# Folding the position-axis DFT with cosine/sine symmetry, so that one 128-column table serves both parts, with a new recombination stage between PSUM and the hi/lo split

A Trainium2 kernel in raw Bass, reviewed for correctness before it was run.

## The reference

~~~python
import jax, jax.numpy as jnp
from jax import lax
import numpy as np
D_MODEL = 2048
BATCH = 1
SEQ = 128
DEPTH = 1
DEC_BATCH = 1
DEC_SEQ = 128
PAST_LEN = 128
GRID_W = 64
NA_HEADS = 8
HEAD_DIM = 128
NA_WIDTH = NA_HEADS * HEAD_DIM
FOURIER_GROUPS = 4
FOURIER_GROUP_DIM = 256
FOURIER_WIDTH = FOURIER_GROUPS * FOURIER_GROUP_DIM
WIN_ROWS_MAX = 8
WIN_COLS = 16
N_GROUPS = 4
EXPERTS_PER_GROUP = 4
N_EXPERTS = N_GROUPS * EXPERTS_PER_GROUP
TOP_K_FINE = 2
EXPERT_HIDDEN = 512
N_MOD = 6
IN_WIDTH = FOURIER_WIDTH + 3 * NA_WIDTH + 2 * D_MODEL
Q_BLOCK = 128
EPS = 1e-6
NEG_INF = -1e30
kernel_name = "hybrid_fnet_natten_hmoe_diffusion_step"
def _rmsnorm(x, g):
    xf = x.astype(jnp.float32)
    y = xf * lax.rsqrt(jnp.mean(xf * xf, axis=-1, keepdims=True) + EPS)
    return (y * g.astype(jnp.float32)).astype(x.dtype)
def _adaln(cvec, w_ada, b_ada):
    mod = jax.nn.silu(cvec) @ w_ada + b_ada
    return jnp.split(mod, N_MOD, axis=-1)
def _modulate(x, g, shift, scale):
    return _rmsnorm(x, g) * (1 + scale) + shift
def _project(h, w_in, b_in):
    b, n, _ = h.shape
    p = h @ w_in + b_in
    o = 0
    u_f = p[..., o:o + FOURIER_WIDTH]; o += FOURIER_WIDTH
    q = p[..., o:o + NA_WIDTH].reshape(b, n, NA_HEADS, HEAD_DIM); o += NA_WIDTH
    k = p[..., o:o + NA_WIDTH].reshape(b, n, NA_HEADS, HEAD_DIM); o += NA_WIDTH
    v = p[..., o:o + NA_WIDTH].reshape(b, n, NA_HEADS, HEAD_DIM); o += NA_WIDTH
    g_a = p[..., o:o + D_MODEL]; o += D_MODEL
    g_b = p[..., o:o + D_MODEL]
    return u_f, q, k, v, g_a, g_b
def _fourier_mix(u):
    b, n, _ = u.shape
    ug = u.reshape(b, n, FOURIER_GROUPS, FOURIER_GROUP_DIM).astype(jnp.float32)
    f = jnp.fft.fft2(ug, axes=(1, 3), norm="ortho").real
    return f.reshape(b, n, FOURIER_WIDTH).astype(u.dtype)
def _ctx_self_attention(q, k, v):
    b, l, h, d = q.shape
    nb = l // Q_BLOCK
    scale = HEAD_DIM ** -0.5
    qb = q.reshape(b, nb, Q_BLOCK, h, d).transpose(1, 0, 2, 3, 4)
    def blk(qi):
        s = jnp.einsum('bqhd,bkhd->bhqk', qi, k).astype(jnp.float32) * scale
        p = jax.nn.softmax(s, axis=-1).astype(v.dtype)
        return jnp.einsum('bhqk,bkhd->bqhd', p, v)
    o = lax.map(blk, qb)
    return o.transpose(1, 0, 2, 3, 4).reshape(b, l, h * d)
def _latent_na(q, k, v, k_ctx, v_ctx, rpb):
    b, n, h, d = q.shape
    rows = n // GRID_W
    kh = min(WIN_ROWS_MAX, rows)
    scale = HEAD_DIM ** -0.5
    qg = q.reshape(b, rows, GRID_W, h, d)
    kg = k.reshape(b, rows, GRID_W, h, d)
    vg = v.reshape(b, rows, GRID_W, h, d)
    col = np.arange(GRID_W)
    col_start = np.clip(col - WIN_COLS // 2, 0, GRID_W - WIN_COLS)
    col_ok = (col[None, :] >= col_start[:, None]) & (col[None, :] < col_start[:, None] + WIN_COLS)
    dc_idx = np.clip(col[None, :] - col[:, None] + WIN_COLS - 1, 0, 2 * WIN_COLS - 2)
    mask = jnp.asarray(np.broadcast_to(col_ok[:, None, :], (GRID_W, kh, GRID_W)).reshape(GRID_W, kh * GRID_W))
    def row_block(args):
        r, q_r = args
        start = jnp.clip(r - kh // 2, 0, rows - kh)
        k_r = lax.dynamic_slice_in_dim(kg, start, kh, axis=1).reshape(b, kh * GRID_W, h, d)
        v_r = lax.dynamic_slice_in_dim(vg, start, kh, axis=1).reshape(b, kh * GRID_W, h, d)
        dr_idx = start + jnp.arange(kh) - r + WIN_ROWS_MAX - 1
        bias = rpb[:, dr_idx][:, :, dc_idx]
        bias = bias.transpose(0, 2, 1, 3).reshape(h, GRID_W, kh * GRID_W).astype(jnp.float32)
        s_nb = jnp.einsum('bqhd,bkhd->bhqk', q_r, k_r).astype(jnp.float32) * scale + bias
        s_nb = jnp.where(mask, s_nb, NEG_INF)
        s_cx = jnp.einsum('bqhd,bchd->bhqc', q_r, k_ctx).astype(jnp.float32) * scale
        p = jax.nn.softmax(jnp.concatenate([s_nb, s_cx], axis=-1), axis=-1).astype(v.dtype)
        nk = kh * GRID_W
        return (jnp.einsum('bhqk,bkhd->bqhd', p[..., :nk], v_r)
                + jnp.einsum('bhqc,bchd->bqhd', p[..., nk:], v_ctx))
    o = lax.map(row_block, (jnp.arange(rows), qg.transpose(1, 0, 2, 3, 4)))
    return o.transpose(1, 0, 2, 3, 4).reshape(b, n, h * d)
def _merge(u_f, na_out, g_a, g_b, w_fourier, w_na_o, w_out):
    a = _fourier_mix(u_f) @ w_fourier
    bb = na_out @ w_na_o
    merged = jax.nn.sigmoid(g_a) * a + jax.nn.sigmoid(g_b) * bb
    return merged @ w_out
def _hier_moe(h, w_rg, b_rg, w_re, b_re, w_g, w_u, w_d):
    shp = h.shape
    t = h.reshape(-1, D_MODEL)
    lg = (t @ w_rg + b_rg).astype(jnp.float32)
    pg = jax.nn.softmax(lg, axis=-1)
    gsel = jnp.argmax(lg, axis=-1)
    p_sel = jnp.take_along_axis(pg, gsel[:, None], axis=1)
    lf = (t @ w_re + b_re).astype(jnp.float32).reshape(-1, N_GROUPS, EXPERTS_PER_GROUP)
    lf_sel = jnp.take_along_axis(lf, gsel[:, None, None], axis=1)[:, 0]
    tv, ti = lax.top_k(lf_sel, TOP_K_FINE)
    wf = jax.nn.softmax(tv, axis=-1) * p_sel
    eid = gsel[:, None] * EXPERTS_PER_GROUP + ti
    comb = jnp.sum(jax.nn.one_hot(eid, N_EXPERTS, dtype=jnp.float32) * wf[..., None], axis=1).astype(h.dtype)
    y = jnp.zeros_like(t)
    for e in range(N_EXPERTS):
        hid = jax.nn.silu(t @ w_g[e]) * (t @ w_u[e])
        y = y + comb[:, e:e + 1] * (hid @ w_d[e])
    return y.reshape(shp)
def setup_inputs(seed: int = 0) -> dict:
    key = jax.random.key(seed)
    ks = jax.random.split(key, 24)
    f32 = jnp.float32
    def nrm(k, shape, scale):
        return jax.random.normal(k, shape, f32) * scale
    cache_shape = (DEC_BATCH, DEPTH, PAST_LEN, NA_HEADS, HEAD_DIM)
    return {
        "x_prompt": nrm(ks[0], (BATCH, SEQ, D_MODEL), 1.0),
        "x_sample": nrm(ks[1], (DEC_BATCH, DEC_SEQ, D_MODEL), 1.0),
        "cache_k_ctx": nrm(ks[2], cache_shape, 1.0),
        "cache_v_ctx": nrm(ks[3], cache_shape, 1.0),
        "c": nrm(ks[4], (DEC_BATCH, D_MODEL), 1.0),
        "c_ctx": nrm(ks[5], (D_MODEL,), 1.0),
        "norm1_g": 1.0 + nrm(ks[6], (DEPTH, D_MODEL), 0.02),
        "norm2_g": 1.0 + nrm(ks[7], (DEPTH, D_MODEL), 0.02),
        "w_ada": nrm(ks[8], (DEPTH, D_MODEL, N_MOD * D_MODEL), 0.5 * D_MODEL ** -0.5),
        "b_ada": nrm(ks[9], (DEPTH, N_MOD * D_MODEL), 0.01),
        "w_in": nrm(ks[10], (DEPTH, D_MODEL, IN_WIDTH), D_MODEL ** -0.5),
        "b_in": nrm(ks[11], (DEPTH, IN_WIDTH), 0.01),
        "w_fourier": nrm(ks[12], (DEPTH, FOURIER_WIDTH, D_MODEL), FOURIER_WIDTH ** -0.5),
        "w_na_o": nrm(ks[13], (DEPTH, NA_WIDTH, D_MODEL), NA_WIDTH ** -0.5),
        "rpb": nrm(ks[14], (DEPTH, NA_HEADS, 2 * WIN_ROWS_MAX - 1, 2 * WIN_COLS - 1), 0.02),
        "w_out": nrm(ks[15], (DEPTH, D_MODEL, D_MODEL), D_MODEL ** -0.5),
        "w_router_group": nrm(ks[16], (DEPTH, D_MODEL, N_GROUPS), D_MODEL ** -0.5),
        "b_router_group": nrm(ks[17], (DEPTH, N_GROUPS), 0.01),
        "w_router_expert": nrm(ks[18], (DEPTH, D_MODEL, N_EXPERTS), D_MODEL ** -0.5),
        "b_router_expert": nrm(ks[19], (DEPTH, N_EXPERTS), 0.01),
        "w_exp_gate": nrm(ks[20], (DEPTH, N_EXPERTS, D_MODEL, EXPERT_HIDDEN), D_MODEL ** -0.5),
        "w_exp_up": nrm(ks[21], (DEPTH, N_EXPERTS, D_MODEL, EXPERT_HIDDEN), D_MODEL ** -0.5),
        "w_exp_down": nrm(ks[22], (DEPTH, N_EXPERTS, EXPERT_HIDDEN, D_MODEL), EXPERT_HIDDEN ** -0.5),
        "final_norm_g": 1.0 + nrm(ks[23], (D_MODEL,), 0.02),
    }
def reference(x_prompt, x_sample, cache_k_ctx, cache_v_ctx, c, c_ctx,
              norm1_g, norm2_g, w_ada, b_ada, w_in, b_in, w_fourier, w_na_o, rpb, w_out,
              w_router_group, b_router_group, w_router_expert, b_router_expert,
              w_exp_gate, w_exp_up, w_exp_down, final_norm_g):
    xp = x_prompt
    xs = x_sample
    k_list = []
    v_list = []
    for l in range(DEPTH):
        sh1c, sc1c, ga1c, sh2c, sc2c, ga2c = _adaln(c_ctx, w_ada[l], b_ada[l])
        mods = _adaln(c, w_ada[l], b_ada[l])
        sh1s, sc1s, ga1s, sh2s, sc2s, ga2s = [m[:, None, :] for m in mods]
        h = _modulate(xp, norm1_g[l], sh1c, sc1c)
        u_f, q, k, v, g_a, g_b = _project(h, w_in[l], b_in[l])
        k_list.append(k)
        v_list.append(v)
        na = _ctx_self_attention(q, k, v)
        xp = xp + ga1c * _merge(u_f, na, g_a, g_b, w_fourier[l], w_na_o[l], w_out[l])
        h2 = _modulate(xp, norm2_g[l], sh2c, sc2c)
        xp = xp + ga2c * _hier_moe(h2, w_router_group[l], b_router_group[l], w_router_expert[l],
                                   b_router_expert[l], w_exp_gate[l], w_exp_up[l], w_exp_down[l])
        h = _modulate(xs, norm1_g[l], sh1s, sc1s)
        u_f, q, k, v, g_a, g_b = _project(h, w_in[l], b_in[l])
        na = _latent_na(q, k, v, cache_k_ctx[:, l], cache_v_ctx[:, l], rpb[l])
        xs = xs + ga1s * _merge(u_f, na, g_a, g_b, w_fourier[l], w_na_o[l], w_out[l])
        h2 = _modulate(xs, norm2_g[l], sh2s, sc2s)
        xs = xs + ga2s * _hier_moe(h2, w_router_group[l], b_router_group[l], w_router_expert[l],
                                   b_router_expert[l], w_exp_gate[l], w_exp_up[l], w_exp_down[l])
    y_prompt = _rmsnorm(xp, final_norm_g)
    y_sample = _rmsnorm(xs, final_norm_g)
    new_k_ctx = jnp.stack(k_list, axis=1)
    new_v_ctx = jnp.stack(v_list, axis=1)
    return (y_prompt, y_sample, new_k_ctx, new_v_ctx)
_drawn_inputs = setup_inputs
def setup_inputs(seed=0):
    import zlib
    import numpy as np
    out = dict(_drawn_inputs(seed))
    spreads = {}
    factors = {'cache_k_ctx': 2.994,
     'norm1_g': 2.919,
     'norm2_g': 6.919,
     'b_ada': 4.295,
     'b_in': 6.191,
     'rpb': 8.0,
     'b_router_group': 8.0,
     'b_router_expert': 8.0,
     'final_norm_g': 2.877}
    for name, (base, spread) in spreads.items():
        noise = np.random.default_rng([zlib.crc32(name.encode()), seed]).standard_normal(out[name].shape)
        drawn = base * np.exp(spread * noise) if base else spread * noise
        out[name] = __import__('jax').numpy.asarray(drawn.astype(out[name].dtype))
    for name, factor in factors.items():
        out[name] = (out[name] * factor).astype(out[name].dtype)
    return out
~~~

## The kernel before

This version passed the check below.

Parts that the change does not touch are left out, as marked.

~~~python
from contextlib import ExitStack
import numpy as np
import concourse.bass as bass
from concourse import mybir
ALU = mybir.AluOpType
ACT = mybir.ActivationFunctionType
F32 = mybir.dt.float32
F32R = mybir.dt.float32r
X = mybir.AxisListType.X
P = 128
TOK = 128
NS = 2
D = 2048
KD = D // P
COL = 512
HEADS, HD = 8, 128
NA = HEADS * HD
FW, FG, FGD = 1024, 4, 256
KF = FW // P
GRID_W, ROWS, WIN = 64, 2, 16
NG, EPG, NE, EH = 4, 4, 16, 512
KE = EH // P
SCALE = float(HD) ** -0.5
EPS = 1e-6
LOAD_K, UNIT_K = 4, 2
RAW, AHEAD = 4, 4
ARAW = 4
MRAW = 11
SCRATCH = 4096
CHUNK_UNITS = KD // UNIT_K
ONE = 1
C_ID = 0
C_DFTN = C_ID + P
C_DFTC = C_DFTN + 2 * TOK
C_MASK = C_DFTC + 2 * 2 * FGD
C_SEL = C_MASK + TOK
C_SELM = C_SEL + 4 * NS
C_SELB = C_SELM + 2 * NS
C_LOW = C_SELB + (NS + 1) * P
C_ALL = C_LOW + 1
R_BEFORE = 0
R_ONES = R_BEFORE + TOK
R_SLOT = R_ONES + TOK
R_RANK = R_SLOT + 64
R_LIMIT = R_RANK + 2 * EPG * EPG
R_CAPS = R_LIMIT + NG + NE
R_ALL = R_CAPS + 3
GFIN_ROW = NS + 1
CAP, PAIR = 64, 2
PAIRS = NE // PAIR
def shape_constants():
    c = np.zeros((P, C_ALL), np.float64)
    c[:, C_ID:C_ID + P] = np.eye(P)
    n = np.arange(TOK)
    ang = 2 * np.pi * (np.outer(n, n) % TOK) / TOK
    c[:, C_DFTN:C_DFTN + TOK] = np.cos(ang) / np.sqrt(TOK)
    c[:, C_DFTN + TOK:C_DFTC] = np.sin(ang) / np.sqrt(TOK)
    m = np.arange(FGD)
    ang = 2 * np.pi * (np.outer(m, m) % FGD) / FGD
    both = np.stack([np.cos(ang), -np.sin(ang)], 1) / np.sqrt(FGD)
    c[:, C_DFTC:C_MASK] = both.reshape(2, P, 2, FGD).transpose(1, 0, 2, 3).reshape(P, -1)
    col = np.arange(GRID_W)
    start = np.clip(col - WIN // 2, 0, GRID_W - WIN)
    ok = (col[None, :] >= start[:, None]) & (col[None, :] < start[:, None] + WIN)
    c[:, C_MASK:C_SEL] = np.where(np.tile(ok, (ROWS, ROWS)), 0.0, -1e30)
    for j in range(4):
        for s in range(NS):
            c[32 * j + s, C_SEL + j * NS + s] = 1.0
            c[32 * j + s, C_SELM + j // 2 * NS + s] = 1.0
            for row in (s, NS, 16 + s, 16 + NS):
                c[32 * j + row, C_SELB + s * P:C_SELB + (s + 1) * P] = 1.0
        for row in (GFIN_ROW, 16 + GFIN_ROW):
            c[32 * j + row, C_SELB + NS * P:C_SELB + (NS + 1) * P] = 1.0
    c[:, C_LOW] = -1.0 * (np.arange(P) % 32 >= 16)
    return c.astype(np.float32)
def routing_constants():
    c = np.ones((P, R_ALL), np.float32)
    c[:, R_BEFORE:R_ONES] = np.triu(np.ones((TOK, TOK)), 1)
    c[:, R_SLOT:R_RANK] = np.arange(CAP)
    e, f = np.mgrid[0:EPG, 0:EPG]
    c[:, R_RANK:R_LIMIT] = np.concatenate([f > e, f < e], 1).reshape(-1)
    c[:, R_LIMIT:R_CAPS] = [1] * NG + [2] * NE
    c[:, R_CAPS:R_ALL] = CAP * np.arange(1, 4)
    return c
class Tally:
# ... lines 86 to 92 left out
def backbone_step(nc, x_prompt, x_sample, cache_k, cache_v, c, c_ctx, norm1_g, norm2_g, w_ada, b_ada,
# ... lines 94 to 109 left out
    NR = HEADS * 3
    skew = nc.dram_tensor("bias_rows", [GRID_W, NR, P], F32, kind="Internal")
    shift_rows = nc.dram_tensor("shift_rows", [NS, D], F32, kind="Internal").ap()
    with ExitStack() as ctx:
# ... lines 114 to 119 left out
        def own(name, shape, dt=F32):
            size = 4 * int(np.prod(shape[1:]))
            return place(name, shape, region((size + 31) // 32 * 32), dt)
        def sem(name):
            return ctx.enter_context(nc.semaphore(name))
        KB = 1024
        h_hi = own("h_hi", [P, KD, NS, TOK], F32R)
        h_lo = own("h_lo", [P, KD, NS, TOK], F32R)
        H = SCRATCH + 128
        xT = place("xT", [P, KD, NS, TOK], H)
        M = at[0]
        w_hi = own("w_hi", [P, AHEAD, UNIT_K, COL], F32R)
# ... lines 132 to 134 left out
        A, F, B = region(32 * KB), region(32 * KB), region(16 * KB)
        x0 = place("x0", [P, NS, D], A)
        araw = place("araw", [P, ARAW, LOAD_K, COL], F)
        uqkv = place("uqkv", [P, NS, FW + 3 * NA], A)
        m_hi = place("m_hi", [P, KD, NS, TOK], A, F32R)
        m_lo = place("m_lo", [P, KD, NS, TOK], A + 16 * KB, F32R)
        t_hi = place("t_hi", [P, NS, D], H, F32R)
        t_lo = place("t_lo", [P, NS, D], H + 16 * KB, F32R)
        f_hi = place("f_hi", [P, KF, NS, TOK], F, F32R)
        f_lo = place("f_lo", [P, KF, NS, TOK], F + 8 * KB, F32R)
        o_hi = place("o_hi", [P, KF, NS, TOK], F + 16 * KB, F32R)
        o_lo = place("o_lo", [P, KF, NS, TOK], F + 24 * KB, F32R)
        x1 = place("x1", [P, NS, D], F)
        ga2b = place("ga2b", [P, NS, D], F + 16 * KB)
        x1T = place("x1T", [P, KD, NS, TOK], F + 16 * KB)
        xg = place("xg", [P, KD, EPG * CAP], A)
        yv = place("yv", [P, NS, 3 * COL], A)
        d_hi = place("d_hi", [P, 2, COL], A + 16 * KB, F32R)
        d_lo = place("d_lo", [P, 2, COL], A + 20 * KB, F32R)
        hidT = place("hidT", [P, 2, KE, PAIR * CAP], A + 24 * KB)
        sg = place("sg", [P, EH], A + 28 * KB)
        hid = place("hid", [P, EH], A + 30 * KB)
        squares = place("squares", [P, D], B)
        htmp = place("htmp", [P, 2, 4, TOK], B + 8 * KB)
        ma = place("ma", [P, NS, COL], B)
        mb = place("mb", [P, NS, COL], B + 4 * KB)
        cst = place("cst", [P, 4, 2, HD], B + 4 * KB)
        qkT = place("qkT", [P, 4, TOK], B + 10 * KB)
        kcT = place("kcT", [P, TOK], B + 12 * KB)
        scr = place("scr", [P, 3, TOK], B + 12 * KB + 512)
        prb = place("prb", [P, 3, TOK], B + 14 * KB)
        vecrows = place("vecrows", [6 * KD, P], B + 12 * KB)
        wr = place("wr", [P, KD, NG + NE], B + 14 * KB)
        rpbpad = place("rpbpad", [NR, P], B + 15 * KB + 512)
        fa = [place(f"fa{half}", [P, 2, FG, NS, TOK], A + (4 + 16 * half) * KB) for half in range(2)]
        pick = place("pick", [P, NS, NE, CAP], B, F32R)
        pickT = place("pickT", [P, PAIRS, NS, TOK], B + 8 * KB, F32R)
        gab = place("gab", [P, 2, NS, COL], B)
        t2 = place("t2", [P, NS, COL], B + 8 * KB)
        yt = place("yt", [P, NS, COL], B + 12 * KB)
        low_b = place("low_b", [P, COL], B, F32R)
        brow = place("brow", [P, 2, COL], B + 8 * KB)
        low_b12 = place("low_b12", [P, COL], B + 12 * KB, F32R)
        shw = place("shw", [P, NS, KD, NG + NE], B + 8 * KB)
        prT = place("prT", [P, 3, TOK], at[0] + 4 * COL)
        garow_r = place("garow_r", [P, NS, COL], at[0], F32R)
        rbi = place("rbi", [P, 2, EPG * CAP], at[0])
        garow = own("garow", [P, NS, COL])
        G = at[0]
        bias = own("bias", [P, HEADS, ROWS, GRID_W])
        bin_ = own("bin", [P, 2, COL])
        mraw_g = place("mraw_g", [P, LOAD_K * COL], G)
        grow = place("grow", [P, COL], G)
        grow_r = place("grow_r", [P, COL], G, F32R)
        sqs = place("sqs", [P, COL], G + 4 * KB)
        C = region((4 * C_ALL + 31) // 32 * 32)
        cst_all = place("cst_all", [P, C_ALL], C)
        cst_route = place("cst_route", [P, R_ALL], C + 4 * C_DFTN)
        ub = [place("ub0", [P, 2, EPG * CAP], at[0]), place("ub1", [P, 2, EPG * CAP], C + 4 * (C_DFTN + 384))]
        modrow = own("modrow", [P, COL])
        ccol = own("ccol", [P, NS, KD])
# ... lines 196 to 223 left out
        ident = cst_all[:, C_ID:C_ID + P]
        dftn = cst_all[:, C_DFTN:C_DFTC]
        dftc = cst_all[:, C_DFTC:C_MASK].rearrange("p (h c n) -> p h c n", h=2, c=2)
        mask = cst_all[:, C_MASK:C_SEL]
        bank = [ctx.enter_context(nc.psum_tensor(f"bank{i}", [P, COL], F32)) for i in range(8)]
# ... lines 229 to 234 left out
        hi_ready, unit_used = sem("hi_ready"), sem("unit_used")
        slots_freed = sem("slots_freed")
        bias_row_in, bias2_row_in, garow_ready = sem("bias_row_in"), sem("bias2_row_in"), sem("garow_ready")
        consts_in, cond_in, x_in, rows_in, router_in = (
            sem("consts_in"), sem("cond_in"), sem("x_in"), sem("rows_in"), sem("router_in"))
        rpb_staged, bias_in = sem("rpb_staged"), sem("bias_in")
        pads_zero, cpad_ready = sem("pads_zero"), sem("cpad_ready")
        vecT_done, vecT_ready = sem("vecT_done"), sem("vecT_ready")
        squares_done, diag_ready, mod_ready = sem("squares_done"), sem("diag_ready"), sem("mod_ready")
        var_ready, root_ready = sem("var_ready"), sem("root_ready")
        norm_done, htmp_ready, h_ready = sem("norm_done"), sem("htmp_ready"), sem("h_ready")
        ada_evac, modrow_ready, modT_done, modT_evac = (
            sem("ada_evac"), sem("modrow_ready"), sem("modT_done"), sem("modT_evac"))
        bin_landed = [sem("bin_landed0"), sem("bin_landed1")]
        chunk_read = sem("chunk_read")
        xT_ready = sem("xT_ready")
        dft1_done, dft1_act, dft1_dve = sem("dft1_done"), sem("dft1_act"), sem("dft1_dve")
        dft2_done, dft2_hi, dft2_lo = sem("dft2_done"), sem("dft2_hi"), sem("dft2_lo")
        ctx_landed = [sem(f"ctx_landed{i}") for i in range(4)]
        qk_done, qkT_ready, kcT_ready = sem("qk_done"), sem("qkT_ready"), sem("kcT_ready")
        scores_done, scores_ready, exp_done, probs_ready = (
            sem("scores_done"), sem("scores_ready"), sem("exp_done"), sem("probs_ready"))
        prT_done, prT_ready, pv_done, o_hi_ready, o_ready = (
            sem("prT_done"), sem("prT_ready"), sem("pv_done"), sem("o_hi_ready"), sem("o_ready"))
        gate_sig, merged_ready = sem("gate_sig"), sem("merged_ready")
        mT_done, m_hi_ready, m_ready = sem("mT_done"), sem("m_hi_ready"), sem("m_ready")
        x1_in, gate_rows_done, gab_ready, x1_ready = (
            sem("x1_in"), sem("gate_rows_done"), sem("gab_ready"), sem("x1_ready"))
        route_done, rr_ready = sem("route_done"), sem("rr_ready")
        rows_zero, norm_rows_in, rows_split, sel_ready = (
            sem("rows_zero"), sem("norm_rows_in"), sem("rows_split"), sem("sel_ready"))
        shift_out, shift_in, shsum_ready, shw_done, gw_ready = (
            sem("shift_out"), sem("shift_in"), sem("shsum_ready"), sem("shw_done"), sem("gw_ready"))
        x1T_done, x1T_ready, norm_rows_done, yt_ready, t_hi_ready, t_ready = (
            sem("x1T_done"), sem("x1T_ready"), sem("norm_rows_done"), sem("yt_ready"), sem("t_hi_ready"), sem("t_ready"))
        rinv_ready = sem("rinv_ready")
        rbi_done, rbi_ready, u_ready, xg_scaled = sem("rbi_done"), sem("rbi_ready"), sem("u_ready"), sem("xg_scaled")
# ... lines 272 to 288 left out
        L_LOOP = P0_CHUNKS * (BLOCKS - 1)
        L_MAIN = 4 * P0_CHUNKS
        L_MERGE = L_MAIN + 4 * (8 - P0_CHUNKS)
        L_OUT = L_MERGE + 4 * 12
        L_ALL = L_OUT + 4 * 4
        A_SUPER = 32
        L_LAST_ADA = L_LOOP + 96 - A_SUPER
        LATE_ADA = 5
        PROJ_COLS = [FW, FW + NA, FW + 2 * NA, FW + COL, FW + NA + COL, FW + 2 * NA + COL, 0, COL]
# ... lines 298 to 302 left out
        ADA_AT = [None] * A_SUPER + [n for n, kind in enumerate(ring_order) if kind == "ada"]
        DENSE_AT = [n for n, kind in enumerate(ring_order) if kind == "dense"]
        RING_LOADS = len(ring_order)
# ... lines 306 to 309 left out
        ADA_PARTS = 32 * (A_SUPER // ARAW)
        ADA_LEAD = 1
# ... lines 312 to 334 left out
        HEAD_AT = [L_LOOP + i for i in (3, 5, 6, 8, 10, 11, 13, 15)]
        DFT_AT = HEAD_AT[7] + 2
        SHIFT_AT = max(DFT_AT + 6, super_end(SHIFT2) + 2)
        COMB_STEPS = 13
        LOADS = NE * 12
        LAST_PIECES = 8
# ... lines 341 to 355 left out
        def round_count(engine):
            engine.wait_ge(rounds_ready, 1)
            return engine.value_load(rounds[0:1, 0:1], min_val=1, max_val=NS * TOK // CAP)
        block = ctx.enter_context(nc.Block())
        @block.sync
        def _(sp):
# ... lines 362 to 427 left out
            def last_down_loads(r):
                for q in range(D // COL):
                    for half in range(2):
                        n = 2 * down_unit(PAIRS - 1, q) + half
                        slot_free(r, n)
                        for x in range(PAIR):
                            row = ((PAIRS - 1) * PAIR + x) * KE + 2 * half
                            sp.dma_start(slab(n % MRAW)[:, 2 * x * COL:(2 * x + 2) * COL].rearrange("p (k m) -> p k m", k=2),
                                         down_v[:, row:row + 2, q * COL:(q + 1) * COL]).then_inc(part_landed[2 * q + half], 16)
            expert_load(2 * RAW + 1, gate_v, 1, 2 * LOAD_K * COL)
            for a in range(96 - LATE_ADA, 95):
# ... lines 439 to 483 left out
        def _(pool):
            nc.gpsimd.memset(rpbpad[:], 0.0).then_inc(pads_zero, 1)
            nc.gpsimd.memset(cpad[:], 0.0).then_inc(pads_zero, 1)
            pool.dma_start(cst_all[:, 0:C_DFTN], constants[:, 0:C_DFTN]).then_inc(consts_in, 16)
            pool.dma_start(cst_all[:, C_MASK:], constants[:, C_MASK:]).then_inc(consts_in, 16)
            sk = skew.ap()
# ... lines 490 to 543 left out
            for n, dst in enumerate((new_k, new_v)):
                pool.dma_start(dst.rearrange("a l t h d -> (a l t) (h d)"),
                               uqkv[:, 0, FW + (1 + n) * NA:FW + (2 + n) * NA]).then_inc(kv_sent, 16)
            load_cached_head(4)
            load_cached_head(5)
            load_cached_head(6)
            pool.dma_start(cst_all[:, C_DFTN:C_MASK], constants[:, C_DFTN:C_MASK]).then_inc(consts_in, 16)
            load_bin(8)
            load_cached_head(7)
# ... lines 553 to 572 left out
            for row in (0, 1, 16, 17):
                for n, src in enumerate((b_ada[0, 4 * D:5 * D], norm2_g[0])):
                    pool.dma_start(brow[row:P:32, n], src.rearrange("(j c) -> j c", j=4)).then_inc(norm_rows_in, 16)
            pool.wait_ge(dft2_done, 4)
            pool.dma_start(cst_route[:], routing).then_inc(routing_in, 16)
            for n in range(12, 16):
# ... lines 579 to 585 left out
        def _(pe):
# ... lines 587 to 597 left out
            def ada_super(a):
# ... lines 599 to 609 left out
                last.then_inc(raw_done[n % RAW], 8)
            def unit(l, half):
                chunk, quad, quads = chunk_of(l)
                first, final = (LOAD_K * quad, LOAD_K * quad + 3) if l < L_MAIN else (0, LOAD_K * quads - 1)
                n, u = DENSE_AT[l], 2 * l + half
                hi, lo = ((h_hi, h_lo) if chunk >= 8 and l < L_OUT and (chunk - 8) % 4 < 2 or l < L_MERGE else
                          (m_hi, m_lo) if l >= L_OUT else
                          (o_hi, o_lo) if (chunk - 8) % 4 == 2 else (f_hi, f_lo))
                pe.wait_ge(raw_done[n % RAW], 8 * (n // RAW) + 4 * half + 4)
                for t in range(UNIT_K):
                    k = LOAD_K * quad + UNIT_K * half + t
                    wh, wl = w_hi[:, u % AHEAD, t], w_lo[:, u % AHEAD, t]
                    for s in range(NS):
# ... lines 623 to 687 left out
            def head_transposes(h):
# ... lines 689 to 695 left out
                for m in range(4):
                    at = FW + m % 2 * NA + h * HD
                    nc.tensor.transpose(bank[4][:, m * P:(m + 1) * P], uqkv[:, m // 2, at:at + HD], ident)
                if h:
                    pe.wait_ge(scores_ready, h)
# ... lines 701 to 711 left out
                for n in range(3):
                    last = nc.tensor.transpose(bank[5][:, n * P:(n + 1) * P], prb[:, n], ident)
                last.then_inc(prT_done, 1)
            def probs_values(h):
                pe.wait_ge(prT_ready, h + 1)
                at = FW + 2 * NA + h * HD
                nc.tensor.matmul(bank[5][:, 0:P], uqkv[:, 0, at:at + HD], prT[:, 0], start=True, stop=True)
                nc.tensor.matmul(bank[5][:, P:2 * P], cst[:, h % 4, 1], prT[:, 1], start=True, stop=False)
                nc.tensor.matmul(bank[5][:, P:2 * P], uqkv[:, 1, at:at + HD], prT[:, 2], start=False, stop=True
                                 ).then_inc(pv_done, 1)
            def dft_positions(b):
                if b == 0:
                    pe.wait_ge(consts_in, 48)
                    pe.wait_ge(chunk_read, reads(7))
                    pe.wait_ge(scores_ready, HEADS)
                if b >= 2:
                    pe.wait_ge((dft1_act, dft1_dve)[b % 2], b // 2)
                for s in range(NS):
                    last = nc.tensor.matmul(bank[(4, 6)[b % 2]][:, s * 256:(s + 1) * 256], uqkv[:, s, b * P:(b + 1) * P],
                                            dftn, start=True, stop=True)
                last.then_inc(dft1_done, 1)
            def dft_channels(o):
                hh, gp = o % 2, o // 2
                if o == 0:
                    pe.wait_ge(dft1_act, 4)
                    pe.wait_ge(dft1_dve, 4)
                    pe.wait_ge(o_ready, HEADS)
                if o == 3:
                    pe.wait_ge(dft2_lo, 1)
                for n in range(4):
                    half, cs = n // 2, n % 2
                    last = nc.tensor.matmul(bank[(5, 4, 6, 5)[o]][:], dftc[:, half, cs, hh * P:(hh + 1) * P],
                                            fa[half][:, cs, 2 * gp:2 * gp + 2], start=n == 0, stop=n == 3)
                last.then_inc(dft2_done, 1)
            def merged_transposes(i):
                pe.wait_ge(merged_ready, i + 1)
                if i == 0:
                    pe.wait_ge(dft2_lo, 4)
                else:
                    pe.wait_ge(m_ready, 2 * i)
                for s in range(NS):
                    for b in range(4):
                        last = nc.tensor.transpose(bank[4 + s][:, b * P:(b + 1) * P],
                                                   ma[:, s, b * P:(b + 1) * P], ident)
                    last.then_inc(mT_done, 1)
            def broadcast(n, s, rows, out):
                pe.wait_ge(sel_ready, 1)
                return nc.tensor.matmul(out[:], selb_r[32 * n:32 * n + 32, s * P:(s + 1) * P], rows[32 * n:32 * n + 32],
                                        start=True, stop=True)
            def gate_rows(n):
                pe.wait_ge(m_ready, 8)
# ... lines 763 to 869 left out
            R = round_count(pe)
            with pe.Fori(0, R) as r:
# ... lines 872 to 967 left out
                def down_quarter(n):
# ... lines 969 to 972 left out
                    for k in range(KE):
                        half = k // 2
                        slot = (2 * unit + half) % MRAW
                        if k % 2 == 0:
                            pe.wait_ge(part_landed[2 * n + half], ADA_PARTS * (2 * n + half < ARAW) + r * 32 + 32)
                        for x in range(PAIR):
                            at = (2 * x + k % 2) * COL
# ... lines 980 to 1077 left out
        def _(act):
            step = Tally(act, act_step)
            def high(u):
# ... lines 1081 to 1085 left out
                r = raw[:, n % RAW, (u % 2) * UNIT_K:(u % 2) * UNIT_K + UNIT_K]
                nc.scalar.activation(w_hi[:, u % AHEAD], r, ACT.Copy).then_inc(hi_ready, 1)
            for s in range(NS):
                act.dma_start(ccol[:, s], (c_ctx, c)[s].rearrange("(p k) -> p k", k=KD) if s == 0
# ... lines 1090 to 1114 left out
            def modulate(b):
# ... lines 1116 to 1120 left out
                act.wait_ge(htmp_ready, 2 * b + 1)
                nc.scalar.activation(h_hi[:, 4 * b:4 * b + 4, 0], htmp[:, 0], ACT.Copy).then_inc(htmp_ready, 1)
            def transposed(b):
                s, g = b % NS, b // NS
                act.wait_ge(norm_done, b + 1)
                nc.scalar.activation(xT[:, 4 * g:4 * g + 4, s], bank[b % 6][:].rearrange("p (k t) -> p k t", k=4), ACT.Copy
                                     ).then_inc(xT_ready, 1)
            def evac_block_rows(b):
                act.wait_ge(ada_done, 8 * b + 8)
                if b:
                    act.wait_ge(modT_done, b)
                nc.scalar.activation(modrow[:], bank[7 - b % 2][:], ACT.Copy).then_inc(modrow_ready, 1)
            for n in range(5):
                transposed(n)
# ... lines 1135 to 1152 left out
            def evac_mod_rows(super_chunk, n):
                super_done(super_chunk)
                act.wait_ge(modT_done, BLOCKS + n)
                if n:
                    act.wait_ge(shift_out, 32)
                nc.scalar.activation(modrow[:], bank[7][:], ACT.Copy).then_inc(modrow_ready, 1)
                act.wait_ge(modrow_ready, BLOCKS + 1 + n)
                act.sem_inc(ada_evac, 1)
            def evac_gate1_rows():
                super_done(GATE1)
                nc.scalar.activation(garow[:, 0], bank[7][:], ACT.Copy).then_inc(garow_ready, 1)
                act.wait_ge(garow_ready, 1)
                act.sem_inc(ada_evac, 1)
            def evac_qk(h):
                act.wait_ge(qk_done, h + 1)
                nc.scalar.activation(qkT[:].rearrange("p c t -> p (c t)"), bank[4][:], ACT.Copy).then_inc(qkT_ready, 1)
            def exponentials(h):
                act.wait_ge(scores_ready, h + 1)
                if h:
                    act.wait_ge(prT_done, h)
                nc.scalar.activation(prb[:, 0], scr[:, 0], ACT.Exp, bias=smx[:, 0:1], accum_out=smx[:, 2:3])
                nc.scalar.activation(prb[:, 1:3], scr[:, 1:3], ACT.Exp, bias=smx[:, 1:2], accum_out=smx[:, 3:4]
                                     ).then_inc(exp_done, 1)
            def evac_probs(h):
                act.wait_ge(prT_done, h + 1)
                nc.scalar.activation(prT[:].rearrange("p c t -> p (c t)"), bank[5][:, 0:3 * P], ACT.Copy
                                     ).then_inc(prT_ready, 1)
            def output_high(h):
                act.wait_ge(pv_done, h + 1)
                nc.scalar.activation(o_hi[:, h:h + 1], bank[5][:, 0:2 * P].rearrange("p (a s t) -> p a s t", a=1, s=2), ACT.Copy
                                     ).then_inc(o_hi_ready, 1)
            def dft_positions(b):
                act.wait_ge(dft1_done, b + 1)
                if b == 0:
                    act.wait_ge(kv_sent, 32)
                nc.scalar.activation(fa[b % 2][:, :, b // 2].rearrange("p c s t -> p s c t"),
                                     bank[4][:].rearrange("p (s c t) -> p s c t", s=2, c=2), ACT.Copy).then_inc(dft1_act, 1)
            def dft_high(o):
                hh, gp = o % 2, o // 2
                act.wait_ge(dft2_done, o + 1)
                nc.scalar.activation(f_hi[:, 4 * gp + hh:4 * gp + hh + 3:2],
                                     bank[(5, 4, 6, 5)[o]][:].rearrange("p (g s t) -> p g s t", g=2, s=2),
                                     ACT.Copy).then_inc(dft2_hi, 1)
            def sigmoid(n):
                act.wait_ge(chunk_read, reads(8 + 4 * (n // 2) + n % 2))
                g = (ma, mb)[n % 2]
                nc.scalar.activation(g[:], g[:], ACT.Sigmoid).then_inc(gate_sig, 1)
            def merged_high(i):
                for s in range(NS):
                    act.wait_ge(mT_done, i * 2 + s + 1)
                    nc.scalar.activation(m_hi[:, 4 * i:4 * i + 4, s], bank[4 + s][:].rearrange("p (k t) -> p k t", k=4),
                                         ACT.Copy).then_inc(m_hi_ready, 1)
            def gate_rows(n):
                act.wait_ge(gate_rows_done, n + 1)
                if n >= 2:
                    act.wait_ge(x1_ready, 2 * n - 2)
                for s in range(NS):
                    ins = nc.scalar.activation(gab[:, n % 2, s], bank[4 + s][:], ACT.Copy)
                ins.then_inc(gab_ready, 1)
            def x1_squares(n, s):
                act.wait_ge(x1_ready, 2 * n + s + 1)
# ... lines 1214 to 1217 left out
            def x1_transposed(n, s):
                act.wait_ge(x1T_done, 2 * n + s + 1)
                nc.scalar.activation(x1T[:, 4 * n:4 * n + 4, s], bank[x1T_bank(n, s)][:].rearrange("p (k t) -> p k t", k=4), ACT.Copy
                                     ).then_inc(x1T_ready, 1)
            def permuted(x, s, n):
                return x[:, s].rearrange("p (k q) -> p k q", k=KD)[:, :, 32 * n:32 * n + 32]
            def token_high(n, s):
                act.wait_ge(yt_ready, 2 * n + s + 1)
                nc.scalar.activation(permuted(t_hi, s, n), yt[:, s].rearrange("p (q k) -> p k q", k=KD), ACT.Copy
                                     ).then_inc(t_hi_ready, 1)
            for l in range(L_LOOP, L_ALL):
# ... lines 1229 to 1278 left out
            act.wait_ge(rinv_ready, 1)
            step.mark(nc.scalar.activation(rr[:, 0], rms[:, 6:8], ACT.Copy))
            nc.scalar.activation(rr[:, 2], rms[:, 6:8], ACT.Copy, bias=1.0, scale=0.0)
            step.settle()
            step.mark(nc.scalar.activation(rneg[:], rr[:, 0].bitcast(F32), ACT.Copy, scale=-1.0))
            step.settle()
            for s in range(NS):
                ins = nc.scalar.activation(rr[:, 1, s:s + 1], rms[:, 6 + s:7 + s], ACT.Identity, bias=rneg[:, s:s + 1])
            ins.then_inc(rr_ready, 1)
            with act.Fori(0, round_count(act)) as r:
                def slot_rows(g):
                    act.wait_ge(rbi_done, r * 4 + g + 1)
                    nc.scalar.activation(rbi[:].rearrange("p c n -> p (c n)"), bank[1][:], ACT.Copy).then_inc(rbi_ready, 1)
                    act.wait_ge(rbi_ready, r * 4 + g + 1)
                def evac_ga2(n):
                    act.wait_ge(ga2_done, r * 4 + n + 1)
                    for s in range(NS):
                        ins = nc.scalar.activation(ga2b[:, s, n * COL:(n + 1) * COL], bank[4 + 2 * (n % 2) + s][:], ACT.Copy)
                    ins.then_inc(ga2_ready, 1)
                def shifts(g, f):
# ... lines 1299 to 1317 left out
                def hidden(i):
                    act.wait_ge(hT_done, r * PAIRS + i + 1)
                    nc.scalar.activation(hidT[:, i % 2].rearrange("p k c -> p (k c)"), bank[2 * (i % 2)][:], ACT.Copy
                                         ).then_inc(hidT_ready, 1)
                def x2_squares(n):
# ... lines 1323 to 1384 left out
        def _(dve):
# ... lines 1386 to 1446 left out
            def add_partial(l):
# ... lines 1448 to 1454 left out
                for s, b in enumerate(banks_of(chunk)):
                    total = uqkv[:, s, col:col + COL]
                    ins = v.tensor_tensor(total, bank[b][:], total if quad else bin_[:, chunk % 2], ALU.add)
                ins.then_inc(chunk_read, 1)
            def read_chunk(chunk):
# ... lines 1460 to 1463 left out
                if chunk < 8:
                    dve.wait_ge(bin_landed[chunk % 2], 16 * (chunk // 2) + 16)
                    col = PROJ_COLS[chunk]
                    for s, b in ((0, b0), (1, b1)):
                        ins = v.tensor_tensor(uqkv[:, s, col:col + COL], bank[b][:], bin_[:, chunk % 2], ALU.add)
                    ins.then_inc(chunk_read, 1)
                elif chunk < 24:
# ... lines 1471 to 1510 left out
            def token_low(n):
                for s in range(NS):
                    dve.wait_ge(t_hi_ready, 2 * n + s + 1)
                    v.tensor_tensor(permuted(t_lo, s, n), yt[:, s].rearrange("p (q k) -> p k q", k=KD),
                                    permuted(t_hi, s, n).bitcast(F32), ALU.subtract).then_inc(t_ready, 1)
            def split_rows(rows, rows_r, hi):
                chained(v.tensor_copy(hi, rows))
# ... lines 1518 to 1535 left out
            def shift_columns():
                dve.wait_ge(shift_in, 32)
                chained(v.tensor_tensor(shp[:, 1], shp[:, 1], shp[:, 0], ALU.subtract))
                chained(v.tensor_tensor(shp[:, 0], shp[:, 0], shp[:, NS], ALU.add))
            def logit_constants():
# ... lines 1541 to 1583 left out
                chained(v.tensor_reduce(smx[:, 0:1], scr[:, 0], X, ALU.max, negate=True))
                chained(v.tensor_reduce(smx[:, 1:2], scr[:, 1:3].rearrange("p a t -> p (a t)"), X, ALU.max,
                                        negate=True))
                dve.sem_inc(scores_ready, 1)
            def normalise(h):
                dve.wait_ge(exp_done, h + 1)
                chained(v.reciprocal(smx[:, 4:6], smx[:, 2:4]))
                chained(v.tensor_scalar(prb[:, 0], prb[:, 0], smx[:, 4:5], None, ALU.mult))
                chained(v.tensor_scalar(prb[:, 1:3], prb[:, 1:3], smx[:, 5:6], None, ALU.mult))
                dve.sem_inc(probs_ready, 1)
            def attention_low(h):
                dve.wait_ge(o_hi_ready, h + 1)
                v.tensor_tensor(o_lo[:, h:h + 1], bank[5][:, 0:2 * P].rearrange("p (a s t) -> p a s t", a=1, s=2),
                                o_hi[:, h:h + 1].bitcast(F32), ALU.subtract).then_inc(o_ready, 1)
            def dft_positions(b):
                dve.wait_ge(dft1_done, b + 1)
                if b == 1:
                    dve.wait_ge(kv_sent, 32)
                v.tensor_copy(fa[b % 2][:, :, b // 2].rearrange("p c s t -> p s c t"),
                              bank[6][:].rearrange("p (s c t) -> p s c t", s=2, c=2)).then_inc(dft1_dve, 1)
            def dft_low(o):
                hh, gp = o % 2, o // 2
                dve.wait_ge(dft2_hi, o + 1)
                sl = slice(4 * gp + hh, 4 * gp + hh + 3, 2)
                v.tensor_tensor(f_lo[:, sl], bank[(5, 4, 6, 5)[o]][:].rearrange("p (g s t) -> p g s t", g=2, s=2),
                                f_hi[:, sl].bitcast(F32), ALU.subtract).then_inc(dft2_lo, 1)
            def merged_low(i):
                for s in range(NS):
                    dve.wait_ge(m_hi_ready, i * 2 + s + 1)
                    v.tensor_tensor(m_lo[:, 4 * i:4 * i + 4, s], bank[4 + s][:].rearrange("p (k t) -> p k t", k=4),
                                    m_hi[:, 4 * i:4 * i + 4, s].bitcast(F32), ALU.subtract).then_inc(m_ready, 1)
            for l in range(L_LOOP, L_ALL + 1):
                if l == L_LOOP + 1:
                    add_mask()
                if L_LOOP < l <= L_MAIN:
                    add_partial(l - 1)
                elif l > L_MAIN:
                    chunk, quad, quads = chunk_of(l - 1)
                    if quad == quads - 1:
                        read_chunk(chunk)
                for h in range(HEADS):
                    if l == HEAD_AT[h] + 2:
                        normalise(h)
# ... lines 1627 to 1714 left out
            R = round_count(dve)
            with dve.Fori(0, R) as r:
# ... lines 1717 to 1734 left out
                def exponents():
# ... lines 1736 to 1739 left out
                    weigh(3, v.tensor_reduce(top_g, groups, X, ALU.max))
                    weigh(4, v.tensor_tensor(arg[:, :, 0:NG], groups, top_g.unsqueeze(2).to_broadcast([P, NS, NG]), ALU.subtract))
                    weigh(5, v.tensor_tensor(arg[:, :, NG:], fine, best.unsqueeze(2).to_broadcast([P, NS, NE]), ALU.subtract))
                    weigh(6, v.tensor_tensor(arg[:, :, NG:], arg[:, :, NG:], chosen[:], ALU.mult))
                    dve.sem_inc(exp_arg, 1)
# ... lines 1745 to 1766 left out
                def add(i, n):
# ... lines 1768 to 1773 left out
                    for s in range(NS):
                        v.tensor_tensor(bank[out + s][:], bank[out + s][:], ga2b[:, s, cols], ALU.mult).then_inc(y_scaled, 1)
                    for s in range(NS):
                        dve.wait_ge(y_scaled, c + s + 1)
# ... lines 1778 to 1782 left out
                def final_gain(n):
                    dve.wait_ge(gfin_done, r * 4 + n + 1)
                    cols = slice(n * COL, (n + 1) * COL)
                    for s in range(NS):
                        dve.wait_ge(x2_ready, r * 8 + 2 * n + s + 1)
                        v.tensor_tensor(yv[:, s, cols], x1[:, s, cols], bank[n][:], ALU.mult).then_inc(yv_ready, 1)
                def last_outputs():
                    i = PAIRS - 1
# ... lines 1791 to 1841 left out
_INS = ["x_prompt", "x_sample", "cache_k_ctx", "cache_v_ctx", "c", "c_ctx", "norm1_g", "norm2_g", "w_ada", "b_ada",
        "w_in", "b_in", "w_fourier", "w_na_o", "rpb", "w_out", "w_router_group", "b_router_group",
        "w_router_expert", "b_router_expert", "w_exp_gate", "w_exp_up", "w_exp_down", "final_norm_g"]
_OUTS = [(1, TOK, D), (1, TOK, D), (1, 1, TOK, HEADS, HD), (1, 1, TOK, HEADS, HD)]
def kernel(**inputs):
# ... lines 1847 to 1850 left out
    for name in _INS:
        a = np.ascontiguousarray(inputs[name])
        arrays[f"in_{name}"] = a
        args.append(nc.dram_tensor(f"in_{name}", a.shape, mybir.dt.from_np(a.dtype), kind="ExternalInput").ap())
    for name, a in (("shape_constants", shape_constants()), ("routing_constants", routing_constants())):
        arrays[name] = a
        args.append(nc.dram_tensor(name, a.shape, F32, kind="ExternalInput").ap())
    for i, shape in enumerate(_OUTS):
        args.append(nc.dram_tensor(f"out_{i}", shape, F32, kind="ExternalOutput").ap())
# ... lines 1860 to 1863 left out
~~~

## The change

The DFT over 128 positions is symmetric: cosine columns k and 128−k are equal, and sine columns are opposite. The change keeps 65 cosine and 63 sine columns in one 128-wide table, which halves the position matmuls, their PSUM evacuation and the channel matmuls. The channel transform leaves an even part (4×65) and an odd part (4×63) side by side in one PSUM bank. VectorE then forms even+odd and a mirrored even−odd in `fsum`, from which ScalarE takes the rounded high part and VectorE the remainder.

~~~diff
--- before.py
+++ after.py
@@ -28,11 +28,12 @@
 MRAW = 11
 SCRATCH = 4096
 CHUNK_UNITS = KD // UNIT_K
 ONE = 1
+COS = TOK // 2 + 1
 C_ID = 0
 C_DFTN = C_ID + P
-C_DFTC = C_DFTN + 2 * TOK
+C_DFTC = C_DFTN + TOK
 C_MASK = C_DFTC + 2 * 2 * FGD
 C_SEL = C_MASK + TOK
 C_SELM = C_SEL + 4 * NS
 C_SELB = C_SELM + 2 * NS
@@ -52,10 +53,10 @@
     c = np.zeros((P, C_ALL), np.float64)
     c[:, C_ID:C_ID + P] = np.eye(P)
     n = np.arange(TOK)
     ang = 2 * np.pi * (np.outer(n, n) % TOK) / TOK
-    c[:, C_DFTN:C_DFTN + TOK] = np.cos(ang) / np.sqrt(TOK)
-    c[:, C_DFTN + TOK:C_DFTC] = np.sin(ang) / np.sqrt(TOK)
+    c[:, C_DFTN:C_DFTN + COS] = np.cos(ang)[:, :COS] / np.sqrt(TOK)
+    c[:, C_DFTN + COS:C_DFTC] = np.sin(ang)[:, 1:COS - 1] / np.sqrt(TOK)
     m = np.arange(FGD)
     ang = 2 * np.pi * (np.outer(m, m) % FGD) / FGD
     both = np.stack([np.cos(ang), -np.sin(ang)], 1) / np.sqrt(FGD)
     c[:, C_DFTC:C_MASK] = both.reshape(2, P, 2, FGD).transpose(1, 0, 2, 3).reshape(P, -1)
@@ -165,9 +166,11 @@
         prb = place("prb", [P, 3, TOK], B + 14 * KB)
         vecrows = place("vecrows", [6 * KD, P], B + 12 * KB)
         wr = place("wr", [P, KD, NG + NE], B + 14 * KB)
         rpbpad = place("rpbpad", [NR, P], B + 15 * KB + 512)
-        fa = [place(f"fa{half}", [P, 2, FG, NS, TOK], A + (4 + 16 * half) * KB) for half in range(2)]
+        fa = [place(f"fa{half}", [P, FG * NS, TOK], A + (4 + 16 * half) * KB) for half in range(2)]
+        fsum = place("fsum", [P, 2 * NS, TOK], B + 12 * KB)
+        fodd = place("fodd", [P, 2 * NS, TOK - COS], A + 8 * KB)
         pick = place("pick", [P, NS, NE, CAP], B, F32R)
         pickT = place("pickT", [P, PAIRS, NS, TOK], B + 8 * KB, F32R)
         gab = place("gab", [P, 2, NS, COL], B)
         t2 = place("t2", [P, NS, COL], B + 8 * KB)
@@ -249,8 +252,9 @@
         chunk_read = sem("chunk_read")
         xT_ready = sem("xT_ready")
         dft1_done, dft1_act, dft1_dve = sem("dft1_done"), sem("dft1_act"), sem("dft1_dve")
         dft2_done, dft2_hi, dft2_lo = sem("dft2_done"), sem("dft2_hi"), sem("dft2_lo")
+        dft2_sum = sem("dft2_sum")
         ctx_landed = [sem(f"ctx_landed{i}") for i in range(4)]
         qk_done, qkT_ready, kcT_ready = sem("qk_done"), sem("qkT_ready"), sem("kcT_ready")
         scores_done, scores_ready, exp_done, probs_ready = (
             sem("scores_done"), sem("scores_ready"), sem("exp_done"), sem("probs_ready"))
@@ -726,9 +730,9 @@
                     pe.wait_ge(scores_ready, HEADS)
                 if b >= 2:
                     pe.wait_ge((dft1_act, dft1_dve)[b % 2], b // 2)
                 for s in range(NS):
-                    last = nc.tensor.matmul(bank[(4, 6)[b % 2]][:, s * 256:(s + 1) * 256], uqkv[:, s, b * P:(b + 1) * P],
+                    last = nc.tensor.matmul(bank[(4, 6)[b % 2]][:, s * TOK:(s + 1) * TOK], uqkv[:, s, b * P:(b + 1) * P],
                                             dftn, start=True, stop=True)
                 last.then_inc(dft1_done, 1)
             def dft_channels(o):
                 hh, gp = o % 2, o // 2
@@ -737,12 +741,14 @@
                     pe.wait_ge(dft1_dve, 4)
                     pe.wait_ge(o_ready, HEADS)
                 if o == 3:
                     pe.wait_ge(dft2_lo, 1)
-                for n in range(4):
-                    half, cs = n // 2, n % 2
-                    last = nc.tensor.matmul(bank[(5, 4, 6, 5)[o]][:], dftc[:, half, cs, hh * P:(hh + 1) * P],
-                                            fa[half][:, cs, 2 * gp:2 * gp + 2], start=n == 0, stop=n == 3)
+                for cs in range(2):
+                    cols = (slice(0, COS), slice(COS, TOK))[cs]
+                    for half in range(2):
+                        last = nc.tensor.matmul(bank[(5, 4, 6, 5)[o]][:, 2 * NS * cols.start:2 * NS * cols.stop],
+                                                dftc[:, half, cs, hh * P:(hh + 1) * P],
+                                                fa[half][:, 2 * NS * gp:2 * NS * (gp + 1), cols], start=half == 0, stop=half == 1)
                 last.then_inc(dft2_done, 1)
             def merged_transposes(i):
                 pe.wait_ge(merged_ready, i + 1)
                 if i == 0:
@@ -1184,16 +1190,15 @@
             def dft_positions(b):
                 act.wait_ge(dft1_done, b + 1)
                 if b == 0:
                     act.wait_ge(kv_sent, 32)
-                nc.scalar.activation(fa[b % 2][:, :, b // 2].rearrange("p c s t -> p s c t"),
-                                     bank[4][:].rearrange("p (s c t) -> p s c t", s=2, c=2), ACT.Copy).then_inc(dft1_act, 1)
+                nc.scalar.activation(fa[b % 2][:, NS * (b // 2):NS * (b // 2 + 1)].rearrange("p s t -> p (s t)"),
+                                     bank[4][:, 0:NS * TOK], ACT.Copy).then_inc(dft1_act, 1)
             def dft_high(o):
                 hh, gp = o % 2, o // 2
-                act.wait_ge(dft2_done, o + 1)
+                act.wait_ge(dft2_sum, 4 * o + 4)
                 nc.scalar.activation(f_hi[:, 4 * gp + hh:4 * gp + hh + 3:2],
-                                     bank[(5, 4, 6, 5)[o]][:].rearrange("p (g s t) -> p g s t", g=2, s=2),
-                                     ACT.Copy).then_inc(dft2_hi, 1)
+                                     fsum[:].rearrange("p (g s) t -> p g s t", g=2), ACT.Copy).then_inc(dft2_hi, 1)
             def sigmoid(n):
                 act.wait_ge(chunk_read, reads(8 + 4 * (n // 2) + n % 2))
                 g = (ma, mb)[n % 2]
                 nc.scalar.activation(g[:], g[:], ACT.Sigmoid).then_inc(gate_sig, 1)
@@ -1598,15 +1603,24 @@
             def dft_positions(b):
                 dve.wait_ge(dft1_done, b + 1)
                 if b == 1:
                     dve.wait_ge(kv_sent, 32)
-                v.tensor_copy(fa[b % 2][:, :, b // 2].rearrange("p c s t -> p s c t"),
-                              bank[6][:].rearrange("p (s c t) -> p s c t", s=2, c=2)).then_inc(dft1_dve, 1)
+                v.tensor_copy(fa[b % 2][:, NS * (b // 2):NS * (b // 2 + 1)].rearrange("p s t -> p (s t)"),
+                              bank[6][:, 0:NS * TOK]).then_inc(dft1_dve, 1)
             def dft_low(o):
                 hh, gp = o % 2, o // 2
+                dve.wait_ge(dft2_done, o + 1)
+                out = bank[(5, 4, 6, 5)[o]]
+                even = out[:, 0:2 * NS * COS].rearrange("p (q t) -> p q t", t=COS)
+                odd = out[:, 2 * NS * COS:].rearrange("p (q t) -> p q t", t=TOK - COS)
+                v.tensor_copy(fodd[:], odd).then_inc(dft2_sum, 1)
+                v.tensor_copy(fsum[:, :, 0:COS:COS - 1], even[:, :, 0:COS:COS - 1]).then_inc(dft2_sum, 1)
+                dve.wait_ge(dft2_sum, 4 * o + 1)
+                v.tensor_tensor(fsum[:, :, 1:COS - 1], even[:, :, 1:COS - 1], fodd[:], ALU.add).then_inc(dft2_sum, 1)
+                v.tensor_tensor(fsum[:, :, TOK - 1:COS - 1:-1], even[:, :, 1:COS - 1], fodd[:], ALU.subtract).then_inc(dft2_sum, 1)
                 dve.wait_ge(dft2_hi, o + 1)
                 sl = slice(4 * gp + hh, 4 * gp + hh + 3, 2)
-                v.tensor_tensor(f_lo[:, sl], bank[(5, 4, 6, 5)[o]][:].rearrange("p (g s t) -> p g s t", g=2, s=2),
+                v.tensor_tensor(f_lo[:, sl], fsum[:].rearrange("p (g s) t -> p g s t", g=2),
                                 f_hi[:, sl].bitcast(F32), ALU.subtract).then_inc(dft2_lo, 1)
             def merged_low(i):
                 for s in range(NS):
                     dve.wait_ge(m_hi_ready, i * 2 + s + 1)
~~~

## The check

The check is the build for the chip, then a run in the instruction-level simulator with its race detector on. The run must end, and the outputs must be finite and agree with the reference within bounds. The ways it can end:

A. it passes
B. a data race: two accesses to the same memory (SBUF, PSUM or DRAM) that nothing orders, a PSUM bank conflict among them
C. a semaphore race: a wait that different increments can meet, or an increment or clear that is not ordered with a wait and can change what the wait sees
D. deadlock or hang: instructions wait on each other for ever, whether the build finds the cycle, the simulator stops, or the run times out
E. NaN or inf turns up in an output or on the way
F. wrong values: finite, but they differ from the reference by more than the check allows
G. a read of memory that was never written or still holds another tile's data, or an access out of bounds
H. the build refuses the kernel: no space, an operand or instruction that the hardware rules do not allow, or a check of the builder such as low-precision accumulation
I. the chip stops the program with an error

## The review, before the run

**Algebra and indices.**
- The table holds cos for 0..64 (65 columns) and `np.sin(ang)[:, 1:COS - 1]` (63 columns), 128 in all.
- For t in 1..63, f[t] = even + odd and f[128−t] = even − odd.
- `fsum[:, :, TOK - 1:COS - 1:-1]` runs 127 down to 65. That is 63 elements, and element j pairs with t = 1+j. ✓
- `0:COS:COS - 1` gives columns 0 and 64. All 128 columns of `fsum` are written before ScalarE reads them.
- The bank splits at 2·NS·65 = 260, and 512 − 260 = 252 = 4·63. ✓
- The order (g s) agrees between `fa` (NS·g+s), the matmul slice 4gp..4gp+4 and the `fsum` rearrange.

**PSUM groups.** `cs` is the outer loop and `half` the inner. The even group is therefore finished before the odd group's `start` clears the bank's written bits. The Trainium skill's PSUM page says such a start clears bits and not data, so columns 0..259 survive.

**Banks.**
- Only VectorE now reads the channel banks.
- Bank 5 is reused at o = 3 behind `pe.wait_ge(dft2_lo, 1)`.
- Banks 4 and 6 are freed by `dft1_act`/`dft1_dve` ≥ 4.
- `merged_transposes(0)` waits for `dft2_lo` ≥ 4.

**Semaphore `dft2_sum`.**
- There are four increments per o, all from VectorE in order.
- The wait at 4o+1 covers the `fodd` copy. The kernel already uses this pattern with `y_scaled`.
- ScalarE waits for 4o+4, so all four writes are done.
- VectorE's wait on `dft2_hi` o+1 then orders its read of `fsum`, and the next round's writes against ScalarE's read.
- The next round's write of `fsum` follows VectorE's own `f_lo` read in program order only. That is write-after-read on one in-order engine. The hazard the skill's VectorE page measures is read-after-write.

**Aliases.**
- `fsum` (B+12..14 KB) covers `kcT` and `scr`. Their last readers, the head 7 scores and exponentials, precede it through `scores_done` and `exp_done`.
- `low_b12` shares those bytes. It appears to be VectorE scratch for `split_rows`, but its call site is not shown.
- `yt` and `pickT` come later.
- `fodd` (A+8 KB, 1008 bytes) covers K of sample 0. VectorE waited for `kv_sent` ≥ 32 at b = 1, and the PE reads of K precede `dft2_done`.
- `m_hi` reaches those bytes only after `dft2_lo` ≥ 4.
- `fa` at 4 KB each lies over Q only.

**Constants region.** C_DFTC = 256 and C_MASK = 1280. `cst_route` takes columns 128..502 and `ub1` 512..1023, both below the mask. The routing DMA still waits for `dft2_done` 4. Later buffers move down by 512 bytes, and their addresses are relative.

**Operands.**
- The add and the subtract each take one PSUM input and one SBUF input.
- The final subtract takes two SBUF inputs, both starting at partition 0.
- fp32 matmuls of N = 260 and 252 fit a bank. The moving operand was already multi-dimensional against a flat output.

**Doubtful places.**
- ScalarE's `dft_high(o)` now depends on the first half of VectorE's `dft_low(o)`; before, it depended on PE alone. If VectorE called `dft_low` one loop step after ScalarE's `dft_high`, behind work needing that later step's high halves, the two would wait on each other. The call sites are not shown. Calls in the same step, with unit work ahead of them on ScalarE, are safe. This cross-engine order deserves the least trust.
- The negative-step destination slice must be accepted by the slicing code. The skill's VectorE page lists a step of −1 as a normal pattern, but no shown line uses one.

**Numerics.** These are the same fp32 products, with the even and odd sums added outside PSUM. The rounding difference is tiny.

A 71%, B 6%, C 1%, D 9%, E 1%, F 3%, G 2%, H 6%, I 1%.

Forecast: A

## The result

The version failed with a data race.

~~~text
RaceCondition: Single-core race (core 0)
WRITE(fsum_91) without proper synchronization with prior op READ(fsum_91) which is DVE instruction #272, but this WRITE is only synchronized with DVE instructions through #271.
Prior Instruction I-8918 : DVE TensorTensor wait:S[dft2_hi]>=1 out=[dt.float32r@f_lo_64_set:[[2048, 128], [512, 2], [1, 256]]] in=[dt.float32@fsum_91_set:[[512, 128], [1, 512]], dt.float32@f_hi_63_set:[[2048, 128], [512, 2], [1, 256]]] op=AluOpType.subtract  update:S[dft2_lo]++1
Current Instruction I-8929 : DVE TensorCopy out=[dt.float32@fsum_91_set:[[512, 128], [64, 8]]] in=[dt.float32@bank4_set:[[512, 128], [65, 4], [64, 2]]]  update:S[dft2_sum]++1
~~~

## The repair

A later version passed the same check. Against the failing version:

~~~diff
--- before.py
+++ after.py
@@ -1603,18 +1603,20 @@
             def dft_positions(b):
                 dve.wait_ge(dft1_done, b + 1)
                 if b == 1:
                     dve.wait_ge(kv_sent, 32)
                 v.tensor_copy(fa[b % 2][:, NS * (b // 2):NS * (b // 2 + 1)].rearrange("p s t -> p (s t)"),
                               bank[6][:, 0:NS * TOK]).then_inc(dft1_dve, 1)
             def dft_low(o):
                 hh, gp = o % 2, o // 2
                 dve.wait_ge(dft2_done, o + 1)
+                if o:
+                    dve.wait_ge(dft2_lo, o)
                 out = bank[(5, 4, 6, 5)[o]]
                 even = out[:, 0:2 * NS * COS].rearrange("p (q t) -> p q t", t=COS)
                 odd = out[:, 2 * NS * COS:].rearrange("p (q t) -> p q t", t=TOK - COS)
                 v.tensor_copy(fodd[:], odd).then_inc(dft2_sum, 1)
                 v.tensor_copy(fsum[:, :, 0:COS:COS - 1], even[:, :, 0:COS:COS - 1]).then_inc(dft2_sum, 1)
                 dve.wait_ge(dft2_sum, 4 * o + 1)
                 v.tensor_tensor(fsum[:, :, 1:COS - 1], even[:, :, 1:COS - 1], fodd[:], ALU.add).then_inc(dft2_sum, 1)
                 v.tensor_tensor(fsum[:, :, TOK - 1:COS - 1:-1], even[:, :, 1:COS - 1], fodd[:], ALU.subtract).then_inc(dft2_sum, 1)
                 dve.wait_ge(dft2_hi, o + 1)
~~~

## Why

**The two accesses.** Both lie in VectorE's `dft_low(o)`.
- The prior read is `v.tensor_tensor(f_lo[:, sl], fsum[:]..., ALU.subtract).then_inc(dft2_lo, 1)`. The tool prints its wait as `S[dft2_hi]>=1`. Since the code waits for `o + 1`, this is o = 0.
- The current write is `v.tensor_copy(fsum[:, :, 0:COS:COS - 1], even[:, :, 0:COS:COS - 1])`. Its input is `bank4`, and `(5, 4, 6, 5)[o]` gives bank 4 only at o = 1. Its output pattern `[64, 8]` is columns 0 and 64 of four rows of 128, which fold into eight elements 64 apart.

So o = 1 overwrites the end columns of `fsum` with nothing ordering that after o = 0's read of all 512 columns.

**Why the order reaches only #271.**
- At o = 0, VectorE waits for `dft2_hi` ≥ 1. ScalarE raises it after `act.wait_ge(dft2_sum, 4 * o + 4)`, that is ≥ 4. The wait therefore proves the four `dft2_sum` instructions of o = 0 complete. The last is the mirrored subtract, which stands directly before the `f_lo` subtract in the function. This fits "through #271" with the read as #272, although the printout does not identify #271.
- #272 itself announces its completion on `dft2_lo`.
- At o = 1, the only wait in `dft_low` before the write is `dve.wait_ge(dft2_done, o + 1)`, raised by PE. Of the shown lines of PE's `dft_channels`, only `if o == 3: pe.wait_ge(dft2_lo, 1)` waits on `dft2_lo`. The PE signal for o = 1 therefore carries nothing about #272.

What remains is VectorE's issue order, which the detector does not count as completion. By the shown lines, the same gap exists at o = 2. It also exists at o = 3, where PE's wait covers o = 0 only, not o = 2.

**Why it is new.** Before the change, the `f_lo` subtract read a PSUM bank that PE filled. VectorE did not rewrite its own source. The change put one `fsum` buffer between the stages and uses it in four trips.

**What has nothing to do with it.**
- ScalarE's read of `fsum` is covered by VectorE's wait on `dft2_hi` in the same trip.
- `fodd` is rewritten before the failing write. Its readers are two of the four `dft2_sum` instructions, so the `dft2_hi` chain covers them.
- The DFT table, the even/odd PSUM groups, the aliases and the negative-step slice are unchanged in the repaired version, which passed.

**The repair.** It adds `if o: dve.wait_ge(dft2_lo, o)`. `dft2_lo` rises by one per trip, on the `f_lo` subtract itself. A value of o at the top of trip o means that the subtracts of trips 0 to o−1 are complete. All later writes of `fsum` in the trip stand behind this wait. It cannot deadlock on its own, since every awaited increment comes from an earlier VectorE instruction. It is a real ordering edge on the disputed buffer, so it cures the fault as the detector defines it.

**Not settled.** The message names one pair. Whether the add and the mirrored subtract would also have been reported is not shown. They stand behind `dve.wait_ge(dft2_sum, 4 * o + 1)`, which sees an instruction issued after #272. The wait is needed before the first write of `fsum`. Placing it below the `fodd` copy should serve as well (not run).

## On a chip

Harm on a chip is not shown. The Trainium skill's VectorE page measures stale same-engine reads after writes, and says that one intervening VectorE op removes them; it measures no write overtaking an earlier read, and here the `fodd` copy stands between the two. Wrong `f_lo` values therefore look unlikely, but nothing shown rules them out.

## The review in hindsight

The review found the exact pair and then cleared it: "The next round's write of `fsum` follows VectorE's own `f_lo` read in program order only. That is write-after-read on one in-order engine." It assumed that issue order on one engine counts as ordering for the race detector. It supported this with a page whose measured hazard between two instructions of the engine on the same data is read-after-write. That speaks to likely harm on the chip, not to what the check accepts.

The code gave a warning. The same function puts `dve.wait_ge(dft2_sum, 4 * o + 1)` between two VectorE instructions, and the `y_scaled` pattern that the review cites does so too. In these places the file does not rely on program order between dependent VectorE instructions.

The next step was to ask which semaphore reports that the `f_lo` subtract is complete. The answer is `dft2_lo`, and VectorE waited on it nowhere in `dft_low`. The one wait in `dft_low` ahead of the write was on `dft2_done`, and in `dft_channels` PE waits on `dft2_lo` only at o = 3.

The review put its least trust in the order of the `dft_high` and `dft_low` calls, and it also doubted the negative-step slice. The repair touches neither, and the repaired version passed. B received 6%.

## What to carry to other kernels

When a change puts one staging buffer between pipeline stages and reuses it per trip, list every reader of the old contents, those on the writer's own engine included. Find for each the semaphore that reports its completion. Under a race detector like this one, an earlier compute instruction on VectorE is ordered before a later one on that engine only as far as a wait or an explicit drain proves it complete, and this holds for write-after-read too. A handshake with the other engine covers that engine's read, not the read which the writer's own engine issues after the handshake.
